# A change to a kernel

A Trainium2 kernel in Tile for eight cores. Each change is traced through the code before it is run; then its result is given, and at the end why.

## The inputs

From the reference program:

~~~python
D_MODEL = 2048
BATCH = 1
SEQ = 256
DEPTH = 1
CHUNK = 64
HEAD_DIM = 64
N_HEADS_A = 16
N_KV_A = 4
GROUP_A = N_HEADS_A // N_KV_A
WINDOW = 128
WINDOW_CHUNKS = WINDOW // CHUNK
N_HEADS_B = 16
IDX_HEADS = 16
IDX_DIM = 64
TOPK = 256
QBLOCK = 128
NUM_BUCKETS = 32
MAX_DISTANCE = 128
FFN_DIM = 5504
EPS = 1e-6
Q_A_W = N_HEADS_A * HEAD_DIM
KV_A_W = N_KV_A * HEAD_DIM
Q_B_W = N_HEADS_B * HEAD_DIM
KV_B_W = HEAD_DIM
QI_W = IDX_HEADS * IDX_DIM
KI_W = IDX_DIM
WI_W = IDX_HEADS
IN_SIZES = (Q_A_W, KV_A_W, KV_A_W, Q_B_W, KV_B_W, KV_B_W, QI_W, KI_W, WI_W, D_MODEL, D_MODEL)
IN_COLS = sum(IN_SIZES)
SPLIT_POINTS = tuple(int(v) for v in np.cumsum(IN_SIZES)[:-1])
kernel_name = "hybrid_swa_sink_dsa_macaron_block"
_drawn_inputs = setup_float32
def setup_float32(seed: int = 0) -> dict:
    key = jax.random.key(0)
    ks = jax.random.split(key, 24)
    f32 = jnp.float32
    def w(k, shape, fan_in):
        return jax.random.normal(k, shape, f32) * (fan_in ** -0.5)
    def gain(k, shape):
        return 1.0 + 0.1 * jax.random.normal(k, shape, f32)
    L = DEPTH
    return {
        "x": jax.random.normal(ks[0], (BATCH, SEQ, D_MODEL), f32),
        "norm_ffn1": gain(ks[1], (L, D_MODEL)),
        "w1_ffn1": w(ks[2], (L, D_MODEL, FFN_DIM), D_MODEL),
        "w3_ffn1": w(ks[3], (L, D_MODEL, FFN_DIM), D_MODEL),
        "w2_ffn1": w(ks[4], (L, FFN_DIM, D_MODEL), FFN_DIM),
        "norm_mix": gain(ks[5], (L, D_MODEL)),
        "w_in": w(ks[6], (L, D_MODEL, IN_COLS), D_MODEL),
        "q_norm_a": gain(ks[7], (L, HEAD_DIM)),
        "k_norm_a": gain(ks[8], (L, HEAD_DIM)),
        "sinks_a": 0.5 * jax.random.normal(ks[9], (L, N_HEADS_A), f32),
        "q_norm_b": gain(ks[10], (L, HEAD_DIM)),
        "k_norm_b": gain(ks[11], (L, HEAD_DIM)),
        "rel_bias": 0.5 * jax.random.normal(ks[12], (NUM_BUCKETS, N_HEADS_A + N_HEADS_B), f32),
        "w_branch_a": w(ks[13], (L, Q_A_W, D_MODEL), Q_A_W),
        "w_branch_b": w(ks[14], (L, Q_B_W, D_MODEL), Q_B_W),
        "w_out": w(ks[15], (L, D_MODEL, D_MODEL), D_MODEL),
        "norm_ffn2": gain(ks[16], (L, D_MODEL)),
        "w1_ffn2": w(ks[17], (L, D_MODEL, FFN_DIM), D_MODEL),
        "w3_ffn2": w(ks[18], (L, D_MODEL, FFN_DIM), D_MODEL),
        "w2_ffn2": w(ks[19], (L, FFN_DIM, D_MODEL), FFN_DIM),
    }
def setup_float32(seed=0):
    import zlib
    import numpy as np
    out = dict(_drawn_inputs(seed))
    spreads = {}
    factors = {'q_norm_a': 6.531, 'k_norm_a': 7.277, 'sinks_a': 8.0, 'q_norm_b': 4.942, 'k_norm_b': 5.361}
    for name, (base, spread) in spreads.items():
        noise = np.random.default_rng([zlib.crc32(name.encode()), seed]).standard_normal(out[name].shape)
        drawn = base * np.exp(spread * noise) if base else spread * noise
        out[name] = __import__('jax').numpy.asarray(drawn.astype(out[name].dtype))
    for name, factor in factors.items():
        out[name] = (out[name] * factor).astype(out[name].dtype)
    return out
def setup_inputs():
    return {k: jnp.asarray(v).astype(jnp.bfloat16) for k, v in setup_float32(0).items()}
~~~

## The kernel

This version passes the check below. Parts that the changes do not touch are left out, as marked.

~~~python
import numpy as np
import ml_dtypes
import concourse.bass as bass
import concourse.tile as tile
from concourse import mybir
from concourse.masks import make_identity
ALL = ("core_a", "core_b", "hbm")
BF = mybir.dt.bfloat16
F32 = mybir.dt.float32
H16 = mybir.dt.float16
ACT = mybir.ActivationFunctionType
ALU = mybir.AluOpType
AX = mybir.AxisListType
ET = mybir.EngineType
GROUPS = [list(range(8))]
P = 128
T = 256
D = 2048
KT = 16
FS = 688
REM = 48
EPS = 1e-6
HALVES = ((0, 128), (128, 128))
NEG = -1.0e30
def input_shard_spec():
    col = (None, None, ALL)
    return {
        "w1_ffn1": col, "w3_ffn1": col, "w2_ffn1": col,
        "w1_ffn2": col, "w3_ffn2": col, "w2_ffn2": col,
        "w_branch_a": col, "w_branch_b": col, "w_out": col,
        "norm_mix": (None, ALL), "norm_ffn2": (None, ALL),
        "sinks_a": (None, ALL),
    }
def _bucket(rel):
    n = np.abs(rel)
    starts = np.array([8, 12, 16, 23, 32, 46, 64, 91])
    large = 7 + (n[:, None] >= starts[None, :]).sum(1)
    return np.where(rel > 0, 16, 0) + np.where(n < 8, n, large)
def kernel(tc: tile.TileContext, ins: dict, outs: list) -> None:
    nc = tc.nc
    V, A, G, PE, S = nc.vector, nc.scalar, nc.gpsimd, nc.tensor, nc.sync
    pid_s = S.partition_id()
    pid_v = V.partition_id()
    x = ins["x"][0]
    w_in = ins["w_in"][0].rearrange("(k p) f -> p k f", p=P)
    out = outs[0][0]
    rel = np.arange(512) - 256
# ... lines 48 to 54 left out
    toep_d = nc.dram_tensor("toep_scratch", [4, P * 513], BF, kind="Internal")
    hr_d = [nc.dram_tensor(f"hid_rem{i}", [8, REM, T], H16, kind="Internal") for i in range(2)]
    from contextlib import ExitStack
    with ExitStack() as ctx:
# ... lines 59 to 63 left out
        def acc(shape=(P, T), dt=F32, name="acc"):
            return pacc.tile(list(shape), dt, name=name, tag="acc")
        def trp(shape, dt, name="tr"):
            return ptr.tile(list(shape), dt, name=name, tag="tr")
        def const(shape, dt, name):
            return pool.tile(list(shape), dt, name=name)
        xg = [const([P, 8, T], H16, f"xg{m}") for m in range(2)]
        xlo = [pool.tile([P, 8, T], H16, name=f"xlo{m}", tag=f"mg{m}") for m in range(2)]
        ssq_g = pool.tile([8, T], F32, name="ssq_g", tag="ssq")
        hid = [[pool.tile([P, 8, T], H16, name=f"hid0_{j}", tag=f"hid{j}") for j in range(5)]]
        state = {}
        all_sems = []
        def open_cc(n, shared, shared_ins, sems):
            if "stack" in state:
                state["stack"].close()
            state["stack"] = ExitStack()
            cc = state["stack"].enter_context(tc.collective(
                replica_groups=GROUPS, shared_outs=shared, shared_ins=shared_ins, sems=sems, stream=n))
            state["cc"], state["sems"] = cc, iter(cc.sems)
        def gather(dst, src, pattern="R p f -> S p R f", acquire=None, rearrange=None):
            s, cc = next(state["sems"]), state["cc"]
            kw = dict(repeat=pattern) if rearrange is None else dict(rearrange=rearrange, sizes={"S": 8})
            inc = cc.remote_dma_broadcast_einops(dst, src, remote_sem=s, **kw)
            cc.wait_inc(s, inc, acquire=[dst if acquire is None else acquire])
        gk = pool.tile([64, 8, T], F32, name="gk", tag="gk")
        sga = const([P, 384], F32, "sga")
        gv_d = nc.dram_tensor("gv_scratch", [8, 64, T], BF, kind="Internal")
        open_cc("ffn1", [t[:] for t in hid[0]] + [t[:] for t in xg + xlo]
                + [ssq_g[:], hr_d[0][:, :, :], gk[:], sga[:], gv_d[:, :, :]], [], 15)
        hidr = {}
        def hidr_tile(f):
            if f not in hidr:
                hidr[f] = pool.tile([96, 4, T], H16, name=f"hidr{f}", tag="hidr")
            return hidr[f]
        TAGS = {"f1k": (T * 4, 6), "b512": (T * 2, 6), "f2k": (2048, 4), "b1k": (1024, 5)}
        def tmp(shape, dt, tag, name):
            nb, bufs = TAGS[tag]
            sz = (4 if dt == F32 else 2) * int(np.prod(shape[1:]))
            assert sz <= nb, (name, sz, nb)
            return wk.tile(list(shape), dt, name=name, tag=tag, bufs=bufs)
        def ld(out, in_, after=None):
            d = S.dma_start(out=out, in_=in_)
            if after is not None:
                tc.add_manual_dep(d.ins, after.ins.name, mybir.DependencyInfo(
                    mybir.DependencyClass.Sync, mybir.DependencyReason.DATA), reason="load after an exchange is sent")
            return d
        identb = const([P, P], BF, "identb")
        make_identity(nc, identb[:])
        identf = const([P, P], F32, "identf")
        make_identity(nc, identf[:])
        epst = const([P, 1], F32, "epst")
        V.memset(epst[:], EPS)
        actj = const([P, 1], F32, "actj")
        A.activation(actj[:], epst[:], ACT.Sqrt)
        onesf = const([P, P], F32, "onesf")
        V.memset(onesf[:], 1.0)
        onesb = const([P, P], BF, "onesb")
        V.memset(onesb[:], 1.0)
        bdiag = const([P, P], BF, "bdiag")
        dupf = const([64, P], F32, "dupf")
        sel16 = const([P, 2, 32], F32, "sel16")
        sel = const([16, 2], F32, "sel")
        def make_consts():
            V.memset(bdiag[:], 0.0)
            V.memset(bdiag[0:64, 0:64], 1.0)
            V.memset(bdiag[64:128, 64:128], 1.0)
            for h in range(2):
                V.tensor_copy(dupf[:, 64 * h:64 * h + 64], identf[0:64, 0:64])
            V.memset(sel16[:], 0.0)
            for h in range(2):
                V.tensor_reduce(out=sel16[:, h, 16 * h:16 * h + 16], in_=identf[:].rearrange("p (r i) -> p i r", i=16),
                                axis=AX.X, op=ALU.add)
            V.tensor_copy(sel[:], identf[0:16, bass.ds(pid_v * 2, 2)])
        g1r = const([16, P], BF, "g1r")
        A.dma_start(out=g1r[:], in_=ins["norm_ffn1"][0].rearrange("(k p) -> k p", p=P))
        tab = const([32, 32], BF, "tab")
        onehot = tmp([32, 512], BF, "b1k", "onehot")
        gr = const([8, P], BF, "gr")
        sinkb = const([P, 1], BF, "sinkb")
        xn = pool.tile([P, 2, D], BF, name="xn", tag="t8a")
        w13 = {}
        def load13(f, half, kr, after=None):
            key = (f, half)
            if key not in w13:
                cw = (624, 768)[half]
                w13[key] = pool.tile([P, KT, cw], BF, name=f"w13_{f}_{half}", tag=f"w13_{half}")
                if half == 0:
                    V.memset(w13[key][:, :, 304:320], 0.0)
            t = w13[key]
            w1, w3 = (ins[f"{n}_ffn{f + 1}"][0].rearrange("(k p) f -> p k f", p=P) for n in ("w1", "w3"))
            a, b = kr
            if half == 0:
                ld(t[:, a:b, 0:304], w1[:, a:b, 0:304], after)
                ld(t[:, a:b, 368:624], w3[:, a:b, 0:256])
            else:
                ld(t[:, a:b, 0:384], w1[:, a:b, 304:688], after)
                ld(t[:, a:b, 384:768], w3[:, a:b, 304:688])
        def load13r(f, after=None):
            w3 = ins[f"w3_ffn{f + 1}"][0].rearrange("(k p) f -> p k f", p=P)
            ld(w13[(f, 0)][:, :, 320:368], w3[:, :, 256:304], after)
        def loadx(q):
            ld(xn[:, :, q * 512:(q + 1) * 512], x[:, q * 512:(q + 1) * 512].rearrange("(b p) f -> p b f", p=P))
        loadx(0)
        loadx(1)
        loadx(2)
        loadx(3)
        load13(0, 0, (0, 4))
        load13(0, 0, (4, 8))
        load13(0, 0, (8, 12))
        load13(0, 0, (12, 16))
        load13r(0)
        for k in range(0, 16, 4):
            load13(0, 1, (k, k + 4))
        G.dma_start(out=tab[:], in_=ins["rel_bias"][:, :])
        G.dma_start(out=onehot[:], in_=onehot_d[:, :])
        G.dma_start(out=gr[0:2, :], in_=ins["norm_mix"][0].rearrange("(k p) -> k p", p=P))
        G.dma_start(out=gr[2:4, :], in_=ins["norm_ffn2"][0].rearrange("(k p) -> k p", p=P))
        for i, n in enumerate(("q_norm_a", "k_norm_a", "q_norm_b", "k_norm_b")):
            for h in range(2):
                G.dma_start(out=gr[4 + i:5 + i, 64 * h:64 * h + 64], in_=ins[n][0:1, :])
        for h in range(2):
            G.dma_start(out=sinkb[64 * h:64 * h + 64, :], in_=ins["sinks_a"][0:1, h:h + 1].to_broadcast([64, 1]))
        w2r, w2 = {}, {}
        def frow(j):
            return 128 * j if j < 2 else REM + 128 * j
        def load2r(f, after=None):
            r = ins[f"w2_ffn{f + 1}"][0].rearrange("(i t r) c -> r t i c", t=2, r=FS)
            w2r[f] = pool.tile([96, 4, T], BF, name=f"w2r_{f}", tag="w2r")
            for t in range(2):
                ld(w2r[f][48 * t:48 * t + 48, :, :], r[256:256 + REM, t, :, :], after)
        def load2(f, j, after=None):
            b = ins[f"w2_ffn{f + 1}"][0].rearrange("(R r) c -> r R c", r=FS)
            w = pool.tile([P, 8, T], BF, name=f"w2_{f}_{j}", tag=f"w2_{j}")
            ld(w[:], b[frow(j):frow(j) + 128, :, :], after)
            w2.setdefault(f, []).append(w)
        xr_n = pool.tile([P, 2, T], BF, name="xr_n", tag="ta")
        wsm = pool.tile([P, KT, P], BF, name="wsm", tag="w4_sm")
# ... lines 201 to 203 left out
        wq = {}
        def load_sm(after):
            ld(xr_n[:], x[:, bass.ds(pid_s * 256, 256)].rearrange("(b p) f -> p b f", p=P), after)
            ld(wsm[:, :, 0:64], w_in[:, :, bass.ds(offa, 64)])
            ld(wsm[:, :, 64:128], w_in[:, :, bass.ds(offb, 64)])
        def load_q(n, m, after):
            o = {"qi": 2688, "qa": 0, "qb": 1536}[n]
            if n not in wq:
                wq[n] = pool.tile([P, KT, P], BF, name=f"w_{n}", tag=f"w4_{n}")
            ld(wq[n][:, m::2, :], w_in[:, m::2, bass.ds(pid_s * 128 + o, 128)], after)
        wg = {}
        def load_g(n, m, after):
            o = {"ga": 3792, "gb": 5840}[n]
            if n not in wg:
                wg[n] = pool.tile([P, KT, T], BF, name=f"w_{n}", tag={"ga": "t8a", "gb": "t8b"}[n])
            ld(wg[n][:, m::2, :], w_in[:, m::2, bass.ds(pid_s * 256 + o, 256)], after)
        gt = const([P, 9], F32, "gt")
        ghalf = const([P, 2], F32, "ghalf")
# ... lines 222 to 225 left out
        def make_gains():
            gtp = trp([P, 8], BF)
            PE.transpose(gtp[:], gr[:], identb[0:8, 0:8])
            V.tensor_copy(gt[:, 0:8], gtp[:])
            V.tensor_copy(gt[:, 8:9], sinkb[:])
            V.tensor_scalar_mul(ghalf[:], gt[:, 0:2], 0.5)
            for i in range(2):
                V.scalar_tensor_tensor(out=gq[:, i:i + 1], in0=gt[:, 4 + 2 * i:5 + 2 * i], scalar=0.125,
                                       in1=gt[:, 5 + 2 * i:6 + 2 * i], op0=ALU.mult, op1=ALU.mult)
        tls = []
        def make_tl():
            tsel = const([32, 4], BF, "tsel")
            V.tensor_copy(tsel[:, 0:2], tab[:, bass.ds(pid_v * 2, 2)])
            V.tensor_copy(tsel[:, 2:4], tab[:, bass.ds(pid_v * 2 + 16, 2)])
            V.memset(biasA[:, 0, 64:128], NEG)
            for i in range(4):
                tl = wk.tile([32, P], BF, name="tl", bufs=4)
                V.tensor_copy(tl[:], tsel[:, i:i + 1].to_broadcast([32, P]))
                tls.append(tl)
        def make_bias():
            for i in range(4):
                tp = trp([P, 512], F32)
                PE.matmul(tp[:], lhsT=tls[i][:], rhs=onehot[:], start=True, stop=True)
                tps = tmp([P, 512], BF, "b1k", "tps")
                A.copy(tps[:], tp[:])
                G.dma_start(out=toep_d[i, :].rearrange("(p f) -> p f", f=513)[:, 0:512], in_=tps[:])
        def hook1(j, inst):
            if j == 0:
                load2(0, 0, inst)
            elif j == 1:
                load2(0, 1, inst)
                make_gains()
                make_bias()
            elif j == 2:
                load2r(0, inst)
                load2(0, 2)
            elif j == 3:
                load2(0, 3, inst)
                load2(0, 4)
            else:
                load_sm(inst)
                load_q("qi", 0, None)
                load_q("qi", 1, None)
        gt1p = trp([P, 16], BF)
        PE.transpose(gt1p[:], g1r[:], identb[0:16, 0:16])
        gt1 = const([P, 16], F32, "gt1")
        V.tensor_copy(gt1[:], gt1p[:])
        xT = pool.tile([P, KT, T], H16, name="xT", tag="t8b")
        ss4 = const([P, 2, 4], F32, "ss4")
        def make_xT(q):
            for half in range(2):
                pt = trp([P, 2, T], BF)
                k0 = 4 * q + 2 * half
                for k in range(2):
                    for b in range(2):
                        PE.transpose(pt[:, k, 128 * b:128 * b + 128], xn[:, b, (k0 + k) * 128:(k0 + k + 1) * 128], identb[:])
                if half == 0:
                    V.tensor_tensor(out=xT[:, k0:k0 + 2, :], in0=pt[:],
                                    in1=gt1[:, k0:k0 + 2].unsqueeze(2).to_broadcast([P, 2, T]), op=ALU.mult)
                else:
                    for k in range(2):
                        A.activation(xT[:, k0 + k, :], pt[:, k, :], ACT.Copy, scale=gt1[:, k0 + k:k0 + k + 1])
        def rsqrt(dst, src, scale, eps=epst):
            lt = tmp([P, 512], F32, "f2k", "lntmp")
            t = lt[0:dst.shape[0], 0:dst.shape[1]]
            A.activation(t, src, ACT.Ln, scale=scale, bias=eps[0:dst.shape[0], :])
            A.activation(dst, t, ACT.Exp, scale=-0.5)
        r1 = pool.tile([P, T], F32, name="r1", tag="rr")
        def make_ss(q):
            for b in range(2):
                junk = tmp([P, 512], BF, "b1k", "junk")
                A.activation(junk[:], xn[:, b, 512 * q:512 * q + 512], ACT.Square, accum_out=ss4[:, b, q:q + 1])
        def make_rc():
            ss = const([P, 2], F32, "ss")
            V.tensor_reduce(out=ss[:], in_=ss4[:], axis=AX.X, op=ALU.add)
            rc = const([P, 2], F32, "rc")
            A.activation(rc[:], ss[:], ACT.Sqrt, scale=1.0 / D, bias=epst[:])
            A.activation(actj[:], rc[:, 0:1], ACT.Silu)
            rci = const([P, 2], F32, "rci")
            V.reciprocal(rci[:], rc[:])
            for b in range(2):
                dg = tmp([P, P], F32, "f1k", "dg")
                V.tensor_scalar_mul(dg[:], identf[:], rci[:, b:b + 1])
                dgs.append(dg)
        dgs = []
        def make_r1():
            r1p = trp([P, T], F32)
            for b in range(2):
                PE.matmul(r1p[:, 128 * b:128 * b + 128], lhsT=onesf[:], rhs=dgs[b][:], start=True, stop=True)
            V.tensor_copy(r1[:], r1p[:])
        def glu(ps1, ps3, r, n, np_, p3):
            u = tmp([P, T], F32, "f1k", "glu_u")
            V.tensor_tensor(out=u[0:np_, 0:n], in0=ps1, in1=r[0:np_, :], op=ALU.mult)
            s = tmp([P, T], F32, "f1k", "glu_s")
            A.activation(s[0:np_, 0:n], u[0:np_, 0:n], ACT.Silu)
            v = tmp([P, T], F32, "f1k", "glu_v")
            V.tensor_tensor(out=v[0:np_, 0:n], in0=ps3, in1=r[p3:p3 + np_, :], op=ALU.mult)
            h = tmp([P, T], H16, "b512", "glu_h")
            i = V.tensor_tensor(out=h[0:np_, 0:n], in0=s[0:np_, 0:n], in1=v[0:np_, 0:n], op=ALU.mult)
            return h, i
        def tilew(f, j, i, k):
            if j < 2:
                c = 128 * j + (0, 368)[i]
                return w13[(f, 0)][:, k, c:c + 128]
            c = 128 * (j - 2) + (0, 384)[i]
            return w13[(f, 1)][:, k, c:c + 128]
        def up(f, ks, xk, r, t0, tn, hook, before_glu=None, in_k=None, part=None):
            def send_rem(pr):
                h, _ = glu(pr[0:REM, 0:tn], pr[64:64 + REM, 0:tn], r, tn, REM, 64)
                gather(hr_d[f][:, :, t0:t0 + tn], h[0:REM, 0:tn], "R p f -> S R p f")
                ld(hidr_tile(f)[:, :, t0:t0 + tn],
                   hr_d[f][:, :, t0:t0 + tn].rearrange("(i t) r f -> (t r) i f", t=2))
            def send(j, ps):
                h, inst = glu(ps[0][:, 0:tn], ps[1][:, 0:tn], r, tn, P, 0)
                gather(hid[f][j][:, :, t0:t0 + tn], h[:, 0:tn])
                hook(j, inst)
            if part == 1:
                return last(hook, ks, xk, tn, send, f)
            pa = [[acc() for _ in range(2)] for _ in range(2)]
            for n, k in enumerate(ks):
                if in_k is not None:
                    in_k(n)
                fl = dict(start=n == 0, stop=n == KT - 1)
                for j in range(2):
                    for i in range(2):
                        PE.matmul(pa[j][i][:, 0:tn], lhsT=tilew(f, j, i, k), rhs=xk(k), **fl)
            if before_glu is not None and f == 0:
                before_glu()
            pr = acc()
            for n, k in enumerate(ks):
                PE.matmul(pr[0:112, 0:tn], lhsT=w13[(f, 0)][:, k, 256:368], rhs=xk(k), start=n == 0, stop=n == KT - 1)
            if before_glu is not None and f == 1:
                before_glu()
            send(0, pa[0])
            send(1, pa[1])
            send_rem(pr)
            if part is None:
                last(hook, ks, xk, tn, send, f)
        def last(hook, ks, xk, tn, send, f):
            for j in range(2, 5):
                ps = [acc() for _ in range(2)]
                for i in range(2):
                    for n, k in enumerate(ks):
                        PE.matmul(ps[i][:, 0:tn], lhsT=tilew(f, j, i, k), rhs=xk(k), start=n == 0, stop=n == KT - 1)
                send(j, ps)
        def in_k1(n):
            if n % 4 == 0 and n < 12:
                make_xT(n // 4 + 1)
            if n == 0:
                for q in range(4):
                    make_ss(q)
            elif n == 8:
                make_rc()
                make_tl()
            elif n == 12:
                make_consts()
        make_xT(0)
        up(0, list(range(KT)), lambda k: xT[:, k, :], r1, 0, T, hook1, make_r1, in_k1)
        xresT = pool.tile([P, 2, T], BF, name="xresT", tag="tb")
        def make_xres():
            xrp = trp([P, 2, T], BF)
            for m in range(2):
                for b in range(2):
                    PE.transpose(xrp[:, m, 128 * b:128 * b + 128], xr_n[:, b, 128 * m:128 * m + 128], identb[:])
            V.tensor_copy(xresT[:], xrp[:])
            for m in range(2):
                V.tensor_scalar_mul(xresg[:, m, :], xresT[:, m, :], gt[:, m:m + 1])
        xresg = pool.tile([P, 2, T], F32, name="xresg", tag="r2k")
        def load_bias():
            for i in range(4):
                rd = toep_d[i, 0:P * 512].rearrange("(p f) -> p f", f=512)
                if i < 2:
                    b0 = 64 * i
                    ld(biasA[b0:b0 + 64, 1:4, :], rd[0:64, 192:320].unsqueeze(1).to_broadcast([64, 3, P]))
                    ld(biasA[b0:b0 + 64, 0, 0:64], rd[0:64, 256:320])
                else:
                    ld(biasB[:, i - 2, 0:128], rd[:, 256:384])
                    ld(biasB[:, i - 2, 128:384], rd[:, 128:384])
        x1 = const([P, 2, T], F32, "x1")
        ssp = trp([P, T], F32, "ssp")
        pss = [acc(), acc()]
        def down1(j, m, first=False, last=False):
            if j == "r":
                for i in range(4):
                    q = PE.matmul(pss[m][:], lhsT=w2r[0][:, i, 128 * m:128 * m + 128], rhs=hidr_tile(0)[:, i, :],
                                  start=False, stop=False)
                return q
            for R in range(8):
                q = PE.matmul(pss[m][:], lhsT=w2[0][j][:, R, 128 * m:128 * m + 128], rhs=hid[0][j][:, R, :],
                              start=first and R == 0, stop=last and R == 7)
            return q
        sqs = []
        def fin1(m):
# ... lines 419 to 422 left out
            xs = tmp([P, T], H16, "b512", "xs")
            A.copy(xs[:], xf[:])
            gather(xg[m][:], xs[:])
            V.scalar_tensor_tensor(out=x1[:, m, :], in0=ps[:], scalar=0.5, in1=xresT[:, m, :],
# ... lines 427 to 440 left out
        make_xres()
        down1(4, 0, last=True)
        load_q("qa", 0, fin1(0))
        down1(0, 1, first=True)
# ... lines 445 to 448 left out
        PE.matmul(ssp[0:1, :], lhsT=onesf[:, 0:1], rhs=sqs[0][:], start=True, stop=False)
        down1(4, 1, last=True)
        fin1(1)
        def proj(ps, w, c, m, src, first=False, last=False):
            for R in range(8):
                PE.matmul(ps[:], lhsT=w[:, 2 * R + m, c:c + 128], rhs=src[m][:, R, :],
                          start=first and R == 0, stop=last and R == 7)
        pp = {"sm": acc(), "qi": acc()}
        proj(pp["sm"], wsm, 0, 0, xg, first=True)
        proj(pp["sm"], wsm, 0, 0, xlo)
# ... lines 459 to 466 left out
        proj(pp["qi"], wq["qi"], 0, 0, xlo)
        proj(pp["sm"], wsm, 0, 1, xlo, last=True)
        sm = tmp([P, T], F32, "f1k", "sm")
        sm_i = V.tensor_copy(sm[0:64, :], pp["sm"][0:64, :])
        gather(gk[:], sm[0:64, :])
        r2p = trp([P, T], F32)
        PE.matmul(r2p[:], lhsT=onesf[0:8, :], rhs=ssq_g[:], start=True, stop=True)
        r2 = pool.tile([P, T], F32, name="r2", tag="rr")
# ... lines 475 to 479 left out
        proj(pp["qi"], wq["qi"], 0, 1, xg)
        proj(pp["qi"], wq["qi"], 0, 1, xlo, last=True)
        qi = const([P, T], F32, "qi")
        A.copy(qi[:], pp["qi"][:])
        qab = pool.tile([P, 2, T], F32, name="qab", tag="ta")
        pp["qa"] = acc()
        kip = trp([P, T], F32)
        PE.matmul(kip[:], lhsT=dupf[:], rhs=gk[:, 5, :], start=True, stop=True)
        kid = tmp([P, T], F32, "f1k", "kid")
        V.tensor_tensor(out=kid[:], in0=kip[:], in1=r2[:], op=ALU.mult)
        wip = trp([P, 2, 2], F32)
        for h in range(2):
            PE.matmul(wip[:, h, :], lhsT=gk[0:16, 6, 128 * h:128 * h + 128], rhs=sel[:], start=True, stop=True)
# ... lines 493 to 498 left out
        for hd in range(2):
            ps = acc([P, 384])
            b0 = 64 * hd
            for h, (a0, a1) in enumerate(((0, 128), (128, 384))):
                PE.matmul(ps[:, a0:a1], lhsT=qi[b0:b0 + 64, 128 * h:128 * h + 128], rhs=kid[b0:b0 + 64, 0:a1 - a0],
                          start=True, stop=True)
            scs.append(ps)
        for h, (a0, a1) in enumerate(((0, 128), (128, 384))):
            V.tensor_scalar(out=t1[:, a0:a1], in0=scs[0][:, a0:a1], scalar1=0.0, scalar2=wi[:, h, 0:1],
                            op0=ALU.max, op1=ALU.mult)
# ... lines 509 to 513 left out
        kab = pool.tile([64, 2, T], F32, name="kab", tag="tb")
        V.tensor_tensor(out=kab[:, 0:1, :], in0=gk[:, bass.ds(pid_v // 2, 1), :], in1=r2[0:64, :].unsqueeze(1), op=ALU.mult)
        V.tensor_tensor(out=kab[:, 1, :], in0=gk[:, 4, :], in1=r2[0:64, :], op=ALU.mult)
        proj(pp["qa"], wq["qa"], 0, 1, xg, last=True)
        V.tensor_tensor(out=qab[:, 0, :], in0=pp["qa"][:], in1=r2[:], op=ALU.mult)
        pp["qb"] = acc()
        proj(pp["qb"], wq["qb"], 0, 0, xg, first=True)
        proj(pp["qb"], wq["qb"], 0, 1, xg, last=True)
        mkt = const([P, 384], BF, "mkt")
        yag = [const([P, 8, P], BF, f"yag{h}") for h in range(2)]
        ybg = [const([P, 8, P], BF, f"ybg{h}") for h in range(2)]
        mg = [pool.tile([P, 8, 2, P], BF, name=f"mg{h}", tag=f"mg{h}") for h in range(2)]
        x2gt = pool.tile([P, 2, 8, 2, P], BF, name="x2gt", tag="gk")
        x2g = [x2gt[:, h] for h in range(2)]
        ssq2t = pool.tile([8, 2, P], F32, name="ssq2t", tag="ssq")
        ssq2_g = [ssq2t[:, h, :] for h in range(2)]
        hid.append([pool.tile([P, 8, T], H16, name=f"hid1_{j}", tag=f"hid{j}") for j in range(5)])
        wb = []
        def load_wb(n, after=None):
            w = pool.tile([P, 8, T], BF, name=f"wb_{n}", tag={"a": "w4_sm", "b": "w4_qi"}[n])
            ld(w[:], ins[f"w_branch_{n}"][0].rearrange("(k p) f -> p k f", p=P), after)
            wb.append(w)
        wo = []
        def load_wo(i, after=None):
            w = pool.tile([P, 8, T], BF, name=f"wo{i}", tag=f"w4_{('qa', 'qb')[i]}")
            ld(w[:], ins["w_out"][0, 1024 * i:1024 * (i + 1), :].rearrange("(k p) f -> p k f", p=P), after)
            wo.append(w)
        adm = const([32, T], BF, "adm")
        ld(adm[:], adm_d[bass.ds(pid_s // 4, 1), :, :].rearrange("a p f -> (a p) f"), smv_i)
        load_g("ga", 0, None)
        load_g("ga", 1, None)
# ... lines 545 to 553 left out
        x1g2 = pool.tile([P, 2, T], F32, name="x1g2", tag="r2k")
        gates = [const([P, 2, T], BF, f"gate_{n}") for n in ("ga", "gb")]
        def gate_mm(n, m):
            ps = acc()
            for mm in range(2):
                proj(ps, wg[n], 128 * m, mm, xg, first=mm == 0, last=mm == 1)
            return ps
        def gate_act(i, m, ps):
            g0 = tmp([P, T], F32, "f1k", "gate0")
            V.tensor_tensor(out=g0[:], in0=ps[:], in1=r2[:], op=ALU.mult)
            A.activation(gates[i][:, m, :], g0[:], ACT.Tanh, scale=0.5)
        def head_sums(src):
            sq = tmp([P, 2, T], BF, "b1k", "hn_sq")
            A.activation(sq[:].rearrange("p a t -> p (a t)"), src, ACT.Square)
            ps = acc([P, 512])
            PE.matmul(ps[:], lhsT=bdiag[:], rhs=sq[:].rearrange("p a t -> p (a t)"), start=True, stop=True)
            return ps
# ... lines 571 to 573 left out
        cur = wk.tile([32, T], F32, name="topk", bufs=1)
        V.tensor_tensor(out=cur[:], in0=scp[:], in1=adm[:], op=ALU.add)
        V.tensor_tensor(out=qab[:, 1, :], in0=pp["qb"][:], in1=r2[:], op=ALU.mult)
        def topk_rounds(n):
            for _ in range(n):
                m8 = wk.tile([32, 8], F32, name="m8")
                V.max(m8[:], cur[:])
                V.match_replace(out=cur[:], in_to_replace=m8[:], in_values=cur[:], imm_value=-3.0e38)
# ... lines 582 to 593 left out
        for ps in (ks_, qs):
# ... lines 595 to 603 left out
        G.tensor_tensor(out=kn[:, 0, :], in0=kc[:, 0, :], in1=rrs[0][:, 0, :], op=ALU.mult)
# ... lines 605 to 608 left out
        G.tensor_tensor(out=kn[:, 1, :], in0=kc[:, 1, :], in1=rrs[0][:, 1, :], op=ALU.mult)
        G.tensor_tensor(out=qnb[:], in0=qab[:, 1, :], in1=rrs[1][:, 1, :], op=ALU.mult)
# ... lines 611 to 623 left out
        mA = wk.tile([P, 4], F32, name="mA")
        V.tensor_reduce(out=mA[:], in_=psA[:], axis=AX.X, op=ALU.max)
        nmA = wk.tile([P, 4], F32, name="nmA")
        V.tensor_scalar(out=nmA[:], in0=mA[:], scalar1=sink, scalar2=-1.0, op0=ALU.max, op1=ALU.mult)
        pA = tmp([P, 4, P], BF, "b1k", "pA")
        dA = wk.tile([P, 4], F32, name="dA")
        eA = wk.tile([P, 4], F32, name="eA")
# ... lines 631 to 636 left out
        mk_i = V.tensor_scalar(out=msk[:], in0=cur[:], scalar1=-2.0e38, scalar2=NEG, op0=ALU.is_gt, op1=ALU.mult)
        for h, (a0, a1) in enumerate(((0, 128), (128, 384))):
            gather(mkt[:, a0:a1], msk[16 * h:16 * h + 16, 0:a1 - a0], "R i s -> S (R i) s")
        load_wo(0, mk_i)
# ... lines 641 to 643 left out
        V.tensor_tensor(out=dA[:], in0=dA[:], in1=eA[:], op=ALU.add)
# ... lines 645 to 648 left out
        for hd in range(2):
            b0 = 64 * hd
            ps = acc([P, 384], name="lgB")
            PE.matmul(ps[:], lhsT=identb[:], rhs=biasB[:, hd, :], start=True, stop=False)
            for h, (a0, a1) in enumerate(((0, 128), (128, 384))):
                PE.matmul(ps[:, a0:a1], lhsT=qnb[b0:b0 + 64, 128 * h:128 * h + 128], rhs=kn[b0:b0 + 64, 1, 0:a1 - a0],
                          start=False, stop=False)
            psB.append(ps)
        pt = trp([P, 4, P], BF)
        for c in range(4):
            PE.transpose(pt[:, c, :], pA[:, c, :], identb[:])
        for hd in range(2):
            PE.matmul(psB[hd][:], lhsT=identb[:], rhs=mkt[:], start=False, stop=True)
        gpb1 = acc()
        proj(gpb1, wg["gb"], 128, 0, xg, first=True)
        nmB = wk.tile([P, 2, 2], F32, name="nmB")
        dB = wk.tile([P, 2, 2], F32, name="dB")
        pBs = [tmp([P, 2, 256], BF, "b1k", "pB") for h in range(2)]
        RB = ((0, 128), (128, 384))
        def b_max(h):
            a0, a1 = RB[h]
            for hd in range(2):
                V.tensor_reduce(out=nmB[:, h, hd:hd + 1], in_=psB[hd][:, a0:a1], axis=AX.X, op=ALU.max, negate=True)
        def b_exp(h):
            a0, a1 = RB[h]
            for hd in range(2):
                A.activation(pBs[h][:, hd, 0:a1 - a0], psB[hd][:, a0:a1], ACT.Exp, bias=nmB[:, h, hd:hd + 1],
                             accum_out=dB[:, h, hd:hd + 1])
        def b_norm(h):
            a0, a1 = RB[h]
            V.reciprocal(dB[:, h, :], dB[:, h, :])
            for hd in range(2):
                V.tensor_scalar_mul(pBs[h][:, hd, 0:a1 - a0], pBs[h][:, hd, 0:a1 - a0], dB[:, h, hd:hd + 1])
        b_max(0)
        pAT = tmp([P, 4, P], BF, "b1k", "pAT")
        V.tensor_copy(pAT[:], pt[:])
        b_max(1)
        b_exp(0)
        b_norm(0)
        yp = acc()
        for c in range(4):
            for hd in range(2):
                PE.matmul(yp[64 * hd:64 * hd + 64, 64 * c:64 * c + 64], lhsT=vn[:, max(0, c - 1), :],
                          rhs=pAT[:, c, 64 * hd:64 * hd + 64], start=True, stop=True)
        yA = const([P, T], BF, "yA")
        ya_i = A.copy(yA[:], yp[:])
        for h in range(2):
            gather(yag[h][:], yA[:, 128 * h:128 * h + 128])
        load13(1, 0, (0, 4), ya_i)
        b_exp(1)
        yB = const([P, T], BF, "yB")
        pBTs = {}
        def b_tr(h):
            nk, pB = h + 1, pBs[h]
            pt = trp([P, 4, P], BF)
            for hd in range(2):
                for kb in range(nk):
                    PE.transpose(pt[:, hd * nk + kb, :], pB[:, hd, 128 * kb:128 * kb + 128], identb[:])
            pBTs[h] = tmp([P, 4, P], BF, "b1k", "pBT")
            V.tensor_copy(pBTs[h][:, 0:2 * nk, :], pt[:, 0:2 * nk, :])
        def b_out(h):
            nk = h + 1
            yp = acc()
            for hd in range(2):
                for kb in range(nk):
                    PE.matmul(yp[64 * hd:64 * hd + 64, 0:128], lhsT=vn[:, 3 + kb, :], rhs=pBTs[h][:, hd * nk + kb, :],
                              start=kb == 0, stop=kb == nk - 1)
            yb_i = A.copy(yB[:, 128 * h:128 * h + 128], yp[:, 0:128])
            gather(ybg[h][:], yB[:, 128 * h:128 * h + 128])
            return yb_i
        tAs, psAs = [], []
        def branchA_mm(h, m):
            if m == 0:
                psAs.append(acc([P, 2, P]))
            for k in range(8):
                PE.matmul(psAs[h][:, m, :], lhsT=wb[0][:, k, 128 * m:128 * m + 128], rhs=yag[h][:, k, :],
                          start=k == 0, stop=k == 7)
        def branchA_gate(h, t0, tn):
            tA = tmp([P, 2, P], F32, "f1k", "tA")
            V.scalar_tensor_tensor(out=tA[:], in0=gates[0][:, :, t0:t0 + tn], scalar=1.0, in1=psAs[h][:], op0=ALU.add, op1=ALU.mult)
            tAs.append(tA)
        b_tr(0)
        b_out(0)
        proj(gpb1, wg["gb"], 128, 1, xg, last=True)
        b_norm(1)
        b_tr(1)
        branchA_mm(0, 0)
        yb_i = b_out(1)
        load13(1, 0, (4, 8), yb_i)
        branchA_mm(0, 1)
        gate_act(0, 1, gps1)
# ... lines 740 to 742 left out
        x2 = x1
        for h, (t0, tn) in enumerate(HALVES):
            ms = tmp([P, 2, P], BF, "b512", "ms")
            ps = acc([P, 2, P])
            for m in range(2):
                for k in range(8):
                    PE.matmul(ps[:, m, :], lhsT=wb[1][:, k, 128 * m:128 * m + 128], rhs=ybg[h][:, k, :],
                              start=k == 0, stop=k == 7)
            if h == 0:
                for m in range(2):
                    branchA_mm(1, m)
            branchA_gate(h, t0, tn)
            tB = tmp([P, 2, P], F32, "f1k", "tB")
            V.scalar_tensor_tensor(out=tB[:], in0=gates[1][:, :, t0:t0 + tn], scalar=1.0, in1=ps[:], op0=ALU.add, op1=ALU.mult)
            ms_i = V.tensor_tensor(out=ms[:], in0=tAs[h][:], in1=tB[:], op=ALU.add)
            gather(mg[h][:].rearrange("p r m f -> p r (m f)"), ms[:].rearrange("p m f -> p (m f)"), acquire=mg[h][:])
        load13(1, 0, (8, 12), ms_i)
        load13(1, 0, (12, 16))
        sq2 = []
        r3 = [const([P, P], F32, f"r3_{h}") for h in range(2)]
        x2n = pool.tile([P, 2, T], F32, name="x2n", tag="x2n")
        def out_proj(h, t0, tn):
            ps = acc([P, 2, P])
            for m in range(2):
                for k in range(KT):
                    PE.matmul(ps[:, m, :], lhsT=wo[k // 8][:, k % 8, 128 * m:128 * m + 128], rhs=mg[h][:, k // 2, k % 2, :],
                              start=k == 0, stop=k == KT - 1)
            xs = tmp([P, 2, P], BF, "b512", "xs2")
            for m in range(2):
                i = V.scalar_tensor_tensor(out=xs[:, m, :], in0=ps[:, m, :], scalar=gt[:, 2 + m:3 + m],
                                           in1=x1g2[:, m, t0:t0 + tn], op0=ALU.mult, op1=ALU.add)
            gather(x2g[h].rearrange("p r m f -> p r (m f)"), xs[:].rearrange("p m f -> p (m f)"), acquire=x2g[h])
            V.tensor_tensor(out=x2[:, :, t0:t0 + tn], in0=ps[:], in1=x1[:, :, t0:t0 + tn], op=ALU.add)
            sq = tmp([P, 2, P], BF, "b512", "sq2")
            A.activation(sq[:], x2[:, :, t0:t0 + tn], ACT.Square)
            sq2.append(sq)
            return i
        def sums(h):
            sp = trp([P, P], F32)
            for m in range(2):
                PE.matmul(sp[:], lhsT=onesb[:], rhs=sq2[h][:, m, :], start=m == 0, stop=m == 1)
            ssr2 = wk.tile([1, P], F32, name="ssr2")
            i = V.tensor_copy(ssr2[:], sp[0:1, :])
            gather(ssq2_g[h], ssr2[:], "R p f -> S (R p) f")
            return i
        def make_r3(h):
            rp = trp([P, P], F32)
            PE.matmul(rp[:], lhsT=onesf[0:8, :], rhs=ssq2_g[h], start=True, stop=True)
            rsqrt(r3[h][:], rp[:], 1.0 / D)
            if h == 1:
                A.activation(actj[:], r3[1][:, 0:1], ACT.Silu)
        xs_i = out_proj(0, *HALVES[0])
        load13r(1, xs_i)
        xs_i = out_proj(1, *HALVES[1])
        load13(1, 1, (0, 4), xs_i)
        sums(0)
        def hook2(j, inst):
            if j == 0:
                load2(1, 0, inst)
            elif j == 1:
                load2(1, 1, inst)
                load2(1, 2)
                load2(1, 3)
            elif j == 2:
                load2(1, 4, inst)
                load2r(1)
        def in_k2(n):
            if n == 4:
                si = sums(1)
                for k in (4, 8, 12):
                    load13(1, 1, (k, k + 4), si)
            elif n == 12:
                make_r3(0)
        def in_k2b(n):
            if n == 4:
                make_r3(1)
        def make_x2n():
            for b in range(2):
                xp = trp([P, T], F32)
                for m in range(2):
                    PE.transpose(xp[:, 128 * m:128 * m + 128], x2[:, m, 128 * b:128 * b + 128], identf[:])
                V.tensor_copy(x2n[:, b, :], xp[:])
        for h, (t0, tn) in enumerate(HALVES):
            up(1, list(range(KT)), lambda k, h=h: x2g[h][:, k // 2, k % 2, :], r3[h], t0, tn,
               (hook2, lambda j, i: None)[h], (None, make_x2n)[h], (in_k2, in_k2b)[h], part=0)
        for h, (t0, tn) in enumerate(HALVES):
            up(1, list(range(KT)), lambda k, h=h: x2g[h][:, k // 2, k % 2, :], r3[h], t0, tn,
               (hook2, lambda j, i: None)[h], part=1)
        outt = pool.tile([P, 2, 8, T], BF, name="outt", tag="t8a")
        open_cc("out", [outt[:]], [], 5)
        for h, c0, cn in ((0, 0, 256), (1, 0, 64), (1, 64, 64), (1, 128, 64), (1, 192, 64)):
            t0, tn = HALVES[h]
            ps = acc()
            for j in range(5):
                for R in range(8):
                    PE.matmul(ps[:, 0:cn], lhsT=hid[1][j][:, R, t0:t0 + tn], rhs=w2[1][j][:, R, c0:c0 + cn],
                              start=(j == 0 and R == 0), stop=False)
            for i in range(4):
                PE.matmul(ps[:, 0:cn], lhsT=hidr_tile(1)[:, i, t0:t0 + tn], rhs=w2r[1][:, i, c0:c0 + cn], start=False, stop=i == 3)
            ob = tmp([P, T], BF, "b512", "ob")
            V.scalar_tensor_tensor(out=ob[:, 0:cn], in0=ps[:, 0:cn], scalar=0.5, in1=x2n[:, h, c0:c0 + cn], op0=ALU.mult, op1=ALU.add)
            gather(outt[:, h, :, c0:c0 + cn], ob[:, 0:cn])
            S.dma_start(out=out[t0:t0 + tn, :].rearrange("p (r f) -> p r f", r=8)[:, :, c0:c0 + cn], in_=outt[:, h, :, c0:c0 + cn])
        state["stack"].close()
~~~

## The check

Each version is built for the chip and then run in the instruction-level simulator with its race detector on. The run must end, and the outputs must be finite and agree with the reference within bounds. A version can fail by a data race, a semaphore race, a deadlock, NaN or inf, wrong values, a read of memory that it has not written, or a refusal by the build. The simulator fills memory that was never written with NaN and refuses most reads of bytes that still belong to an earlier tile. Tile gives a tile its slot at its first write; tiles of one tag take their slots in the order in which the code first writes them, while other ready work may be reordered; a deadlock over slots is found when the kernel is built. The race detector takes semaphore waits and drains, with what follows from them, as order. Queue order serves between TensorE's matmuls and transposes, except in the row-tile case below; on another engine it does not order a compute instruction's write after an earlier compute instruction's read, whatever the distance. It also counts as data races, when nothing orders them, two engines on one PSUM bank and 32-partition quadrant, reads included; two matmuls from different row tiles of one tiling mode into one bank and quadrant; and two Pool instructions in which different Q7 cores both read or both write the same 16 partitions, the cores being counted from each operand's start partition. A wait on an engine's compute instruction covers its earlier compute instructions. Most reads of SBUF or PSUM bytes last written under another tensor's name are refused, padding included.

## Change 1, to the kernel above

~~~diff
--- before.py
+++ after.py
@@ -107,6 +107,8 @@
                 tc.add_manual_dep(d.ins, after.ins.name, mybir.DependencyInfo(
                     mybir.DependencyClass.Sync, mybir.DependencyReason.DATA), reason="load after an exchange is sent")
             return d
+        onesb = const([P, P], BF, "onesb")
+        V.memset(onesb[:], 1.0)
         identb = const([P, P], BF, "identb")
         make_identity(nc, identb[:])
         identf = const([P, P], F32, "identf")
@@ -117,8 +119,6 @@
         A.activation(actj[:], epst[:], ACT.Sqrt)
         onesf = const([P, P], F32, "onesf")
         V.memset(onesf[:], 1.0)
-        onesb = const([P, P], BF, "onesb")
-        V.memset(onesb[:], 1.0)
         bdiag = const([P, P], BF, "bdiag")
         dupf = const([64, P], F32, "dupf")
         sel16 = const([P, 2, 32], F32, "sel16")
@@ -145,33 +145,24 @@
         def load13(f, half, kr, after=None):
             key = (f, half)
             if key not in w13:
-                cw = (624, 768)[half]
+                cw = (640, 768)[half]
                 w13[key] = pool.tile([P, KT, cw], BF, name=f"w13_{f}_{half}", tag=f"w13_{half}")
                 if half == 0:
-                    V.memset(w13[key][:, :, 304:320], 0.0)
+                    V.memset(w13[key][:].rearrange("p k (i c) -> p k i c", i=2)[:, :, :, 304:320], 0.0)
             t = w13[key]
             w1, w3 = (ins[f"{n}_ffn{f + 1}"][0].rearrange("(k p) f -> p k f", p=P) for n in ("w1", "w3"))
             a, b = kr
             if half == 0:
                 ld(t[:, a:b, 0:304], w1[:, a:b, 0:304], after)
-                ld(t[:, a:b, 368:624], w3[:, a:b, 0:256])
+                ld(t[:, a:b, 320:624], w3[:, a:b, 0:304])
             else:
                 ld(t[:, a:b, 0:384], w1[:, a:b, 304:688], after)
                 ld(t[:, a:b, 384:768], w3[:, a:b, 304:688])
-        def load13r(f, after=None):
-            w3 = ins[f"w3_ffn{f + 1}"][0].rearrange("(k p) f -> p k f", p=P)
-            ld(w13[(f, 0)][:, :, 320:368], w3[:, :, 256:304], after)
         def loadx(q):
             ld(xn[:, :, q * 512:(q + 1) * 512], x[:, q * 512:(q + 1) * 512].rearrange("(b p) f -> p b f", p=P))
-        loadx(0)
-        loadx(1)
-        loadx(2)
-        loadx(3)
-        load13(0, 0, (0, 4))
-        load13(0, 0, (4, 8))
-        load13(0, 0, (8, 12))
-        load13(0, 0, (12, 16))
-        load13r(0)
+        for q in range(4):
+            loadx(q)
+            load13(0, 0, (4 * q, 4 * q + 4))
         for k in range(0, 16, 4):
             load13(0, 1, (k, k + 4))
         G.dma_start(out=tab[:], in_=ins["rel_bias"][:, :])
@@ -242,20 +233,18 @@
                 tl = wk.tile([32, P], BF, name="tl", bufs=4)
                 V.tensor_copy(tl[:], tsel[:, i:i + 1].to_broadcast([32, P]))
                 tls.append(tl)
-        def make_bias():
-            for i in range(4):
-                tp = trp([P, 512], F32)
-                PE.matmul(tp[:], lhsT=tls[i][:], rhs=onehot[:], start=True, stop=True)
-                tps = tmp([P, 512], BF, "b1k", "tps")
-                A.copy(tps[:], tp[:])
-                G.dma_start(out=toep_d[i, :].rearrange("(p f) -> p f", f=513)[:, 0:512], in_=tps[:])
+        def make_bias(i):
+            tp = trp([P, 512], F32)
+            PE.matmul(tp[:], lhsT=tls[i][:], rhs=onehot[:], start=True, stop=True)
+            tps = tmp([P, 512], BF, "b1k", "tps")
+            A.copy(tps[:], tp[:])
+            G.dma_start(out=toep_d[i, :].rearrange("(p f) -> p f", f=513)[:, 0:512], in_=tps[:])
         def hook1(j, inst):
             if j == 0:
                 load2(0, 0, inst)
             elif j == 1:
                 load2(0, 1, inst)
                 make_gains()
-                make_bias()
             elif j == 2:
                 load2r(0, inst)
                 load2(0, 2)
@@ -266,6 +255,11 @@
                 load_sm(inst)
                 load_q("qi", 0, None)
                 load_q("qi", 1, None)
+        def warm(n):
+            wp = trp([P, P], F32)
+            for _ in range(n):
+                PE.matmul(wp[:], lhsT=onesb[:], rhs=onesb[:], start=True, stop=True)
+        warm(28)
         gt1p = trp([P, 16], BF)
         PE.transpose(gt1p[:], g1r[:], identb[0:16, 0:16])
         gt1 = const([P, 16], F32, "gt1")
@@ -325,7 +319,7 @@
             return h, i
         def tilew(f, j, i, k):
             if j < 2:
-                c = 128 * j + (0, 368)[i]
+                c = 128 * j + (0, 320)[i]
                 return w13[(f, 0)][:, k, c:c + 128]
             c = 128 * (j - 2) + (0, 384)[i]
             return w13[(f, 1)][:, k, c:c + 128]
@@ -342,6 +336,7 @@
             if part == 1:
                 return last(hook, ks, xk, tn, send, f)
             pa = [[acc() for _ in range(2)] for _ in range(2)]
+            pr = acc()
             for n, k in enumerate(ks):
                 if in_k is not None:
                     in_k(n)
@@ -349,37 +344,43 @@
                 for j in range(2):
                     for i in range(2):
                         PE.matmul(pa[j][i][:, 0:tn], lhsT=tilew(f, j, i, k), rhs=xk(k), **fl)
-            if before_glu is not None and f == 0:
-                before_glu()
-            pr = acc()
-            for n, k in enumerate(ks):
-                PE.matmul(pr[0:112, 0:tn], lhsT=w13[(f, 0)][:, k, 256:368], rhs=xk(k), start=n == 0, stop=n == KT - 1)
-            if before_glu is not None and f == 1:
+                PE.matmul(pr[:, 0:tn], lhsT=w13[(f, 0)][:, k, :].rearrange("p (i c) -> p i c", i=2)[:, :, 256:320],
+                          rhs=xk(k), **fl)
+            if before_glu is not None:
                 before_glu()
             send(0, pa[0])
             send(1, pa[1])
             send_rem(pr)
             if part is None:
-                last(hook, ks, xk, tn, send, f)
-        def last(hook, ks, xk, tn, send, f):
-            for j in range(2, 5):
+                ps = [[acc() for _ in range(2)] for _ in range(2)]
+                for n, k in enumerate(ks):
+                    if n % 4 == 2:
+                        make_bias(n // 4)
+                    for j in range(2):
+                        for i in range(2):
+                            PE.matmul(ps[j][i][:], lhsT=tilew(f, j + 2, i, k), rhs=xk(k), start=n == 0, stop=n == KT - 1)
+                for j in range(2):
+                    send(j + 2, ps[j])
+                last(hook, ks, xk, tn, send, f, (4,))
+        def last(hook, ks, xk, tn, send, f, js=(2, 3, 4)):
+            for j in js:
                 ps = [acc() for _ in range(2)]
                 for i in range(2):
                     for n, k in enumerate(ks):
                         PE.matmul(ps[i][:, 0:tn], lhsT=tilew(f, j, i, k), rhs=xk(k), start=n == 0, stop=n == KT - 1)
                 send(j, ps)
         def in_k1(n):
-            if n % 4 == 0 and n < 12:
+            if n % 4 == 3 and n < 12:
                 make_xT(n // 4 + 1)
-            if n == 0:
-                for q in range(4):
-                    make_ss(q)
-            elif n == 8:
+                make_ss(n // 4 + 1)
+            if n == 12:
                 make_rc()
                 make_tl()
-            elif n == 12:
+            elif n == 14:
                 make_consts()
         make_xT(0)
+        make_ss(0)
+        warm(8)
         up(0, list(range(KT)), lambda k: xT[:, k, :], r1, 0, T, hook1, make_r1, in_k1)
         xresT = pool.tile([P, 2, T], BF, name="xresT", tag="tb")
         def make_xres():
@@ -792,7 +793,6 @@
             if h == 1:
                 A.activation(actj[:], r3[1][:, 0:1], ACT.Silu)
         xs_i = out_proj(0, *HALVES[0])
-        load13r(1, xs_i)
         xs_i = out_proj(1, *HALVES[1])
         load13(1, 1, (0, 4), xs_i)
         sums(0)
~~~

### Trace

1. The hunks in order.
 - `onesb` and its memset move ahead of `identb`.
 - `load13` half 0: the tile is 640 columns wide instead of 624 (tag `w13_0`), the zero memset covers two pads, and w3 lands at 320:624. `load13r` goes. `loadx` and `load13` alternate.
 - `make_bias(i)` does one table, and the `hook1` call goes.
 - `warm(n)` is added, writing a `tr` PSUM tile; it is called with 28 and with 8.
 - `tilew` offset 368 becomes 320.
 - `up`: `pr` is taken before the loop and its matmul goes inside; for `part is None` a four-tile loop handles j = 2, 3 with `make_bias` inside; `last` takes `js`.
 - `in_k1` trips move to 3, 7, 11, 12, 14; `make_ss(0)` and `warm(8)` run before `up`.
 - `load13r(1, xs_i)` goes.

2. `w13` coverage: is every column written under that name? The view `"p k (i c) -> p k i c", i=2` gives c = 320, so `[:, :, :, 304:320]` is columns 304:320 and 624:640. DMAs write 0:304 (w1) and 320:624 (w3). The union is 0:640, without overlap. For f = 0, the four calls give k 0:4, 4:8, 8:12, 12:16. For f = 1, `load13(1, 0, ...)` is still called with (0,4), (4,8), (8,12), (12,16), so the removed remainder load is replaced by the wider w3 load. The memset stays the first write of each tile, so the slot of `w13_0` is taken there, after the f = 0 readers are released.

3. Indices. j = 0: w1 at 0:128, w3 at 320:448, which is w3 columns 0:128. j = 1: 128:256 and 448:576, w3 columns 128:256. The remainder operand is `[:, :, 256:320]` of the view: 256:320 and 576:640. Output rows 0:48 are w1 256:304, rows 48:64 the zero pad, rows 64:112 w3 256:304 (576 − 320 = 256), rows 112:128 the zero pad. `send_rem` reads `pr[0:REM]` and `pr[64:64 + REM]`, exactly these rows. Halves 1 are unchanged.

4. Is the stationary operand legal? It has dim 0 on partitions, then steps (320, 2) and (1, 64): 128 columns, matching 128 output partitions. The Trainium skill's SBUF page says dim 0 alone gives the partitions and later dims are element steps along the partition; 320 stays inside the 640-element row for one k. It is bf16 at an even byte address. Whether fast weight load handles a two-block column set is not stated for the build; nothing printed refuses it. It remains a small risk.

5. SBUF growth: 16 × 16 × 2 = 512 bytes per partition on one tag. The printed tags and constants come to roughly 201 KiB of the 208 usable, but many tiles (`kn`, `kc`, `qnb`, `vn`, `t1`, `msk` and others) are in left-out lines, so no total can be formed. The growth is small; this is left as a residual doubt.

6. PSUM banks. Pool depths are left out. First writes under `acc` at trip 0: pa00, pa01, pa10, pa11, pr. Formerly `pr` was also written before the sends read `pa`, so the order of first writes is the same. With five or six buffers all five coexist. With four, `pr`'s first matmul would need a pa bank freed by `glu`, which needs only pa matmuls and r1, not `pr`; the other ready matmuls could proceed, unless TensorE is held to the written order. In the second phase, the new ps tiles take a bank still free or banks freed by `send(0)` and `send(1)`, both emitted earlier and neither dependent on the new ps. The final `last(..., (4,))` takes two more, after `send(2)` and `send(3)`. No cycle appears.

7. `in_k1` by trips. Before the loop, `make_xT(0)` writes k 0:4. n = 0..2 read k 0..2. n = 3: `make_xT(1)` writes 4:8 and `make_ss(1)`, then k = 3 is multiplied. n = 7: q = 2, k 8:12. n = 11: q = 3, k 12:16. n = 12 reads k = 12, already written. `ss4` columns q = 0, 1, 2, 3 are all written before `make_rc` at n = 12 reads them. `dgs` is filled there, and `make_r1` runs after the loop, before any `glu` reads `r1`. `make_consts` at n = 14 writes `bdiag`, `dupf`, `sel`, whose readers come after `up`.

8. `make_bias`: n % 4 == 2 gives n = 2, 6, 10, 14 and i = 0, 1, 2, 3. `tls` has four entries from n = 12 of the previous loop, held in four `tl` buffers. `onehot` shares tag `b1k` with five buffers and stays live until i = 3; eight `junk` tiles pass through the others, as many as before, then four `tps`. Could the sixth tile be stuck on `onehot`'s slot? Slots come from the free pool, and each `junk` is freed by its own activation, so four remain to circulate. All four `toep_d` writes are traced inside `up(0, ...)`, before `load_bias` can be called, since it is defined afterwards; the call site itself is left out.

9. `warm`: `onesb` is memset before any use. `wp` is 512 bytes in one `tr` bank, full 128-row matmuls each with start=True, never read. Does reuse of that bank race? The next user's first write is from TensorE, in queue order, and the warm matmuls use all four row groups, a different tiling mode from the K = 16 transpose of `g1r`, so the row-tile clause of one mode does not apply. The later readers wait on the newer matmul, and a wait covers TensorE's earlier ones. The K = 32 bias matmuls write whole `tr` tiles of their own.

10. Accumulation flags: five groups interleave in `up`, four in the second loop. The Trainium skill's PSUM page says a start clears the whole 2 KiB bank on the quadrants written. Each group is its own `acc` tile and two live tiles never share a bank, so no partial sum is cut. `ps[j][i][:]` has 256 columns and tn = 256.

11. Exchanges: the order of `gather` calls is send 0, 1, remainder, 2, 3, 4, as before, so each takes the same semaphore in turn. `hook1` still sees j = 0..4: `load2` pieces 0, 1, then the remainder and 2, then 3 and 4, then `load_sm` and the `qi` loads. `w2[0]` is appended in order 0..4.

12. f = 1 path: `part=0` skips the new four-tile loop, and `part=1` returns through `last` with js (2, 3, 4). `make_r3(0)` at n = 12 and `make_r3(1)` at n = 4 still precede their `glu`. `make_x2n` already followed `pr` for f = 1. The removed `load13r(1, xs_i)` took with it a wait on `xs_i`, an ordering for timing only; the w3 remainder now waits with the slot release as the rest of the tile does.

13. Weighing: coverage, indices and trip order all close. The riskiest new access is the two-block `pr` weight read, closed for content by the two-pad memset together with `ld(t[:, a:b, 320:624], w3[:, a:b, 0:304])`. Residual doubts are the 512 extra bytes and the build's acceptance of the split stationary operand; either would be a refusal. The forecast is that the version passes.

Verdict before the run: it passes the check (chance of passing: 84 in 100).

### Result

The version was refused by the build.

~~~text
AssertionError: matmul: the stationary operand (lhsT) lowers to [[10240, 128], [320, 2], [1, 64]], which must be a [K, M] pattern with exactly one free dimension (got 3 dims including the partition dim); slice or rearrange lhsT so its free dims merge (the compiler back end: "RHS AP can only have one free dimension")
~~~

## Trying a fix

The build accepts one free dimension in the stationary operand of a matmul like this one. In `up`, the new `pr` matmul takes `w13[(f, 0)][:, k, :]` viewed as `i c` with i = 2 and cut to 256:320. Row length is 16 × 640 = 10240 elements, so the pattern is [10240, 128], [320, 2], [1, 64]. The blocks 256:320 and 576:640 lie 320 apart and cannot merge. The new layout, w3 whole at 320:624, together with this view set it off. One repair is to put w1 256:304, the pad and w3 256:304 side by side for every k before the loop reads that k. Loading the w3 remainder at 320:368 with each `load13` piece does so, keeping one `pr` matmul inside the loop; two 64-column matmuls would also be accepted in form but interleave two accumulation groups in one bank.

~~~diff
--- before.py
+++ after.py
@@ -146,8 +146,8 @@
             key = (f, half)
             if key not in w13:
-                cw = (640, 768)[half]
+                cw = (624, 768)[half]
                 w13[key] = pool.tile([P, KT, cw], BF, name=f"w13_{f}_{half}", tag=f"w13_{half}")
                 if half == 0:
-                    V.memset(w13[key][:].rearrange("p k (i c) -> p k i c", i=2)[:, :, :, 304:320], 0.0)
+                    V.memset(w13[key][:, :, 304:320], 0.0)
             t = w13[key]
             w1, w3 = (ins[f"{n}_ffn{f + 1}"][0].rearrange("(k p) f -> p k f", p=P) for n in ("w1", "w3"))
@@ -155,5 +155,6 @@
             if half == 0:
                 ld(t[:, a:b, 0:304], w1[:, a:b, 0:304], after)
-                ld(t[:, a:b, 320:624], w3[:, a:b, 0:304])
+                ld(t[:, a:b, 320:368], w3[:, a:b, 256:304])
+                ld(t[:, a:b, 368:624], w3[:, a:b, 0:256])
             else:
                 ld(t[:, a:b, 0:384], w1[:, a:b, 304:688], after)
@@ -320,5 +321,5 @@
         def tilew(f, j, i, k):
             if j < 2:
-                c = 128 * j + (0, 320)[i]
+                c = 128 * j + (0, 368)[i]
                 return w13[(f, 0)][:, k, c:c + 128]
             c = 128 * (j - 2) + (0, 384)[i]
@@ -345,6 +346,5 @@
                     for i in range(2):
                         PE.matmul(pa[j][i][:, 0:tn], lhsT=tilew(f, j, i, k), rhs=xk(k), **fl)
-                PE.matmul(pr[:, 0:tn], lhsT=w13[(f, 0)][:, k, :].rearrange("p (i c) -> p i c", i=2)[:, :, 256:320],
-                          rhs=xk(k), **fl)
+                PE.matmul(pr[0:112, 0:tn], lhsT=w13[(f, 0)][:, k, 256:368], rhs=xk(k), **fl)
             if before_glu is not None:
                 before_glu()
~~~

The operand `256:368` is one run of 112 columns, a form the passing kernel built. Columns 0:304, 304:320, 320:368 and 368:624 are all written for each k, for both f, and rows 0:48 and 64:112 of `pr` remain the ones read. The tile returns to 624 columns, so the 512 added bytes go. Open risks are the left-out pool depths, with five `acc` tiles live in the loop, and faults in `warm` or the moved `make_bias` that the refusal hid. Chance of passing: 85 in 100.

The patched version passed the check.

The run confirms that the build accepts `256:368` and that loads, loop and `warm` pass together; no hunk was tested alone, and the patched version was not run on a chip. The patch cures the fault and keeps the `pr` matmul in the loop. It gives up the single w3 load: each half 0 piece takes three loads, not two. The two 64-column matmuls set aside would write different quadrants, so their starts would not clear each other's bits. No other printed place needs mending.

## Why change 1 failed

The rule comes from the message: the stationary operand here is to be a [K, M] pattern with one free dimension, so two dims must merge, which needs an outer step equal to the inner count times the inner step; here that is 64 × 1, and the outer step is 320. Before the change, w1's tail, the zero pad and w3's tail lay side by side, and `w13[(f, 0)][:, k, 256:368]` was one run of 112 columns.

On a chip. The build refuses this version, so no program exists and nothing reaches a chip.

The trace in hindsight. Step 4 went wrong. It formed the exact pattern, "steps (320, 2) and (1, 64)", then accepted it on the page's rule for dim 0 and later dims along a partition, which limits where an operand reaches, not how many free dims the stationary operand may have. It then leaned on "nothing printed refuses it", the absence of a rule, and step 13 carried the same doubt into a forecast of passing.

The printed code held the warning. The earlier layout, with w3's tail loaded separately by `load13r`, had a cost of one more load that bought a contiguous operand, and the change removed it. The other printed lhsT operands have one free dim. The TensorE page's fast-weight-load row also describes a single column step.

Step 5's doubt about space was not this fault, since the message concerns shape alone; the patched version is back at 624 columns, so its run does not settle whether the extra 512 bytes would have fitted. The bank conclusion of step 6 and the trip order of step 7 hold for the patched version, which keeps `pr` in the loop. It also keeps `warm`, on which step 9 bears, and passed.

To carry over. When a change makes a matmul's lhsT a sliced or rearranged view, write out its [step, count] list and check that, without `perf_mode=DoubleRow`, the free dims merge into one. Evenly stepped columns are one dim; blocks of several columns with a gap between them are two, and without `perf_mode=DoubleRow`, which takes a 3D pattern, the build refuses them.
